# A change to a kernel

A Trainium2 kernel in raw Bass. Each change is traced through the code before it is run; then its result is given, and at the end why.

## The inputs

From the reference program:

~~~python
D_MODEL = 1024
BATCH = 1
SEQ = 256
DEPTH = 2
N_MEM = 256
D_MIX = D_MODEL
NSA_HEADS = 8
NSA_KV_HEADS = 2
NSA_GROUP = NSA_HEADS // NSA_KV_HEADS
HEAD_DIM = 64
D_NSA = NSA_HEADS * HEAD_DIM
D_KV = NSA_KV_HEADS * HEAD_DIM
ROT_DIM = HEAD_DIM // 4
ROPE_THETA = 500000.0
CMP_BLOCK = 32
CMP_STRIDE = 16
CMP_HIDDEN = 256
SEL_BLOCK = 64
SEL_TOPN = 16
WINDOW = 512
Q_BLOCK = 128
D_CONV = D_MIX // 4
CONV_WIDTH = 31
D_POOL = D_MIX // 4
POOL_WINDOWS = (2, 4, 8, 16)
POOL_GROUP = D_POOL // len(POOL_WINDOWS)
IN_SPLITS = (D_NSA,) + (D_KV,) * 6 + (3 * NSA_HEADS, D_CONV, D_CONV, D_POOL)
IN_OFFSETS = tuple(int(v) for v in np.cumsum(IN_SPLITS)[:-1])
D_IN = sum(IN_SPLITS)
XA_HEADS = 4
XA_HEAD_DIM = D_MODEL // XA_HEADS
PEER_HEADS = 8
PEER_KEYS = 128
PEER_EXPERTS = PEER_KEYS ** 2
PEER_QDIM = 256
PEER_HALF = PEER_QDIM // 2
PEER_TOPK = 16
TOKEN_CHUNK = 128
EPS = 1e-6
NEG = -1e30
FORCE = 1e4
kernel_name = 'hymba_style_nsa_conv_pool_peer_block'
~~~

The reference program's inputs, by name, type and shape:

~~~text
x: float32 [1, 256, 1024]
mem: float32 [1, 256, 1024]
positions: int32 [1, 256]
norm_mix_g: float32 [2, 1024]
w_in: float32 [2, 1024, 2072]
cmp_pe: float32 [2, 2, 32, 64]
cmp_w1: float32 [2, 2, 2048, 256]
cmp_w2: float32 [2, 2, 256, 64]
conv_w: float32 [2, 31, 256]
conv_b: float32 [2, 256]
conv_ln_g: float32 [2, 256]
conv_ln_b: float32 [2, 256]
conv_pw_w: float32 [2, 256, 256]
conv_pw_b: float32 [2, 256]
pool_w: float32 [2, 4, 64, 64]
pool_scale: float32 [2, 256]
w_out: float32 [2, 1024, 1024]
norm_xa_g: float32 [2, 1024]
norm_mem_g: float32 [2, 1024]
xa_wq: float32 [2, 1024, 1024]
xa_wkv: float32 [2, 1024, 2048]
xa_wo: float32 [2, 1024, 1024]
norm_ffn_g: float32 [2, 1024]
peer_wq: float32 [2, 1024, 2048]
peer_subkeys: float32 [2, 2, 128, 128]
peer_u: float32 [2, 16384, 1024]
peer_v: float32 [2, 16384, 1024]
final_g: float32 [1024]
~~~

## The kernel

This version passes the check below. Parts that the changes do not touch are left out, as marked.

~~~python
from contextlib import ExitStack
import math
import numpy as np
import concourse.bass as bass
from concourse import mybir
F32 = mybir.dt.float32
I32 = mybir.dt.int32
U32 = mybir.dt.uint32
ALU = mybir.AluOpType
ACT = mybir.ActivationFunctionType
AX = mybir.AxisListType
P = 128
D = 1024
KC = D // P
TILES = 2
S = TILES * P
DEPTH = 2
STAGES = DEPTH * TILES
N_MEM = 256
HEADS, KV_HEADS, HD = 8, 2, 64
CMP_BLOCK, CMP_STRIDE, CMP_HIDDEN = 32, 16, 256
N_CMP = (S - CMP_BLOCK) // CMP_STRIDE + 1
NC = 16
CONV_W = 31
HIST = CONV_W - 1
POOL_WINDOWS = (2, 4, 8, 16)
XH = 4
PH, PK, TOPK = 8, 128, 16
EXPERTS = PK * PK
PAIRS = PH * TOPK
EPS = 1e-6
NEG = -1e30
# ... lines 33 to 43 stand in the diff
ZW = 1536
SMALL = {}
# ... lines 46 to 76 left out
JOB_BLOCKS = {"AB": ["ab"], "ZQ": ["zq"], "ZK1": ["zk1"], "ZK2": ["zk2"], "HID": ["ck", "cv"], "WO0": ["wo0"],
              "WO1": ["wo1"], "XQ0": ["xq0"], "XQ1": ["xq1"], "XW0": ["xo0"], "XW1": ["xo1"], "PQ0": ["pq0"],
              "PQ1": ["pq1"], "PQ2": ["pq2"], "PQ3": ["pq3"], "MK0": ["mk0"], "MK2": ["mk1"], "MV0": ["mv0"],
# ... lines 80 to 86 stand in the diff
        "cmp_scores", "sel_scores", "cmp_probs", "conv3", "cmp_out", "sel_turn", "win_scores", "sel_out",
        "conv_norm", "win_turn", "conv_act", "conv_silu", "win_out", "small_branches", "mix_turn", "wo0", "wo1",
        "xa_norm", "xq0", "xq1", "xa_scores", "xa_turn", "xa_out", "xo0", "xo1", "ffn_norm", "pq0", "sub_scores0",
# ... lines 90 to 100 left out
FIRST_PLAN = ["mix_norm", "rope_tables", "ab", "conv_in", "zq", "mem_norm", "conv0", "zk1", "conv1", "mem_gain",
# ... lines 102 to 107 left out
              "gates0", "pq2", "sub_scores1", "pq3", "sub_scores2", "sub_scores3"]
LAST_PLAN = ["rank1", "rank_pairs1", "gates1", "look_up1", "rank2", "rank_pairs2", "gates2", "look_up2", "rank3",
# ... lines 110 to 129 stand in the diff
TURN_PARTS.append(2 * math.pi - sum(TURN_PARTS))
ROUNDER = 1.5 * 2 ** 23
SIGNALS = [
# ... lines 133 to 137 left out
    "rope_reduced", "zeroed", "routed",
    "scalar_step", "norm_squares", "norm_std", "x_normed", "z_copied", "gate_exp", "b_exp", "q_turned",
# ... lines 140 to 147 stand in the diff
    with ExitStack() as ctx:
        def sb(name, shape, dt=F32):
# ... lines 150 to 157 stand in the diff
        mem_t = sb("mem_t", [P, KC, N_MEM])
        xs = sb("xs", [P, TILES * D])
# ... lines 160 to 162 left out
        area3 = sb("area3", [P, 2048])
# ... lines 164 to 172 left out
        h_ffn = sb("h_ffn", [P, D])
        hc = sb("hc", [P, 2, HIST + P])
        conv = sb("conv", [P, 2, P])
        conv_u = sb("conv_u", [P, 2, P])
# ... lines 177 to 184 stand in the diff
        fixed = sb("fixed", [P, HEADS + TOPK + HALF + 2 * KC])
        head_mask, iota16, freqs = fixed[:, 0:8], fixed[:, 8:24], fixed[:, 24:32]
        gain_mem = fixed[:, 32:48]
        pos = sb("pos", [P, TILES], I32)
        cos_t = sb("cos_t", [P, TILES * 20 * HALF])
# ... lines 190 to 207 stand in the diff
        probs = area1[:, :].rearrange("p (h k) -> p h k", h=HEADS)
        x_probs = area1[:, 0:XH * N_MEM].rearrange("p (h k) -> p h k", h=XH)
        half_s = area1[:, :].rearrange("p (j n) -> p j n", j=16)
        cmp_in = area2[:, 0:1024].rearrange("p (k c n) -> p k c n", k=2, c=16)
        probs_t = area2[:, :].rearrange("p (h c t) -> p h c t", h=HEADS, c=2)
        xprobs_t = area2[:, 0:1024].rearrange("p (h c t) -> p h c t", h=XH, c=2)
# ... lines 214 to 219 stand in the diff
        o_sum, o_one = area3[:, 1024:1536], area3[:, 1536:2048]
        junk = h_t[:, :, :].rearrange("p c t -> p (c t)")
# ... lines 222 to 229 stand in the diff
        drained = [ctx.enter_context(nc.semaphore(f"bank_drained{j}")) for j in range(BANKS)]
        stage_sems = sorted(sem.num for sem in (*sems.values(), *w_landed, *filled, *drained))
        assert stage_sems[-1] - stage_sems[0] == len(stage_sems) - 1
        def small(name, lo=0, n=None):
            at, w = SMALL[name]
            return smalls[:, at + lo:at + (w if n is None else lo + n)]
        def tile_const(name, lo=0, n=None):
            at, w = TC[name]
            return tcon[:, at + lo:at + (w if n is None else lo + n)]
        def stage(dense, experts, mem_layer=None, first=False, last=False):
            plan = LAST_PLAN if last else FIRST_PLAN if first else PLAN if mem_layer is None else MEM_PLAN
            turns = {} if first else LAST_TURNS if last else TURNS if mem_layer is None else MEM_TURNS
# ... lines 242 to 246 left out
            slot = {n: i for i, n in enumerate(blocks)}
# ... lines 248 to 259 stand in the diff
                eng.wait_ge(filled[at[job] % BANKS], at[job] // BANKS + 1)
            def wait_drained(eng, job):
                eng.wait_ge(drained[at[job] % BANKS], at[job] // BANKS + 1)
            def drain(ins, job):
                ins.then_inc(drained[at[job] % BANKS], 1)
            def weights(name):
                return w_ring[:, slot[name] % RING, :].rearrange("p (c n) -> p c n", c=KC)
            class Steps:
                def __init__(self, eng, sem):
                    self.eng, self.sem, self.n = eng, sem, 0
                def mark(self, ins):
                    ins.then_inc(self.sem, 1)
                    self.n += 1
                def settle(self, back=0):
                    if self.n - back > 0:
                        self.eng.wait_ge(self.sem, self.n - back)
                def __call__(self, ins):
                    self.mark(ins)
                    self.settle()
            def batches(eng, batch, b0, b1):
# ... lines 280 to 304 stand in the diff
                    def load_tile_consts():
                        sp.dma_start(tcon[:, :], a["tile_consts"][bass.ds(tile, 1), :, :].rearrange(
                            "a p n -> (a p) n")).then_inc(sems["tile_consts_loaded"], 16)
                    if first:
                        sp.dma_start(xs[:, 0:D], a["x"][:, 0, :]).then_inc(sems["x_loaded"], 16)
                        sp.dma_start(ident[:, :], a["ident"]).then_inc(sems["ident_loaded"], 16)
# ... lines 311 to 313 left out
                    if dense is not None and not first:
# ... lines 315 to 321 stand in the diff
                            wait_filled(sp, last_use[blocks[i - RING]])
# ... lines 323 to 326 left out
                        if i == 1:
                            if first:
                                load_tile_consts()
                                sp.dma_start(fixed[:, :], a["fixed"]).then_inc(sems["fixed_loaded"], 16)
                                sp.dma_start(pos[:, :], a["positions"]).then_inc(sems["fixed_loaded"], 16)
                                sp.dma_start(mem_raw, a["mem"]).then_inc(sems["mem_loaded"], 16)
                                sp.dma_start(xs[:, D:2 * D], a["x"][:, 1, :]).then_inc(sems["x_later_loaded"], 16)
                            load_gain(a["ffn_gain"][bass.ds(layer, 1), :, :].rearrange("a p n -> (a p) n"))
                    if last:
                        load_gain(a["final_gain"])
                        for t in range(TILES):
                            sp.wait_ge(sems["out_ready"], t + 1)
                            sp.dma_start(a["out"][t * P:(t + 1) * P, :], xs[:, t * D:(t + 1) * D]).then_inc(
                                sems["out_stored"], 16)
                        sp.wait_ge(sems["out_stored"], 16 * TILES)
                @block.gpsimd
                def _(pool):
                    def stage_idx(source, half):
                        nc.gpsimd.tensor_copy(idx_batch[:, half * B:(half + 1) * B], source).then_inc(
                            sems["idx_staged"], 1)
                    def gather(b, half, staged):
# ... lines 348 to 376 stand in the diff
                            for k in range(QUARTER):
# ... lines 378 to 421 stand in the diff
                        norms[0] += 1
                        dve.wait_ge(sems["norm_squares"], norms[0])
                        v.tensor_scalar(st[:, 1:2], st[:, 0:1], 1.0 / D, EPS, ALU.mult, ALU.add).then_inc(
# ... lines 425 to 427 left out
                    def gain_rows(jobs2, gain):
                        for i, job in enumerate(jobs2):
                            wait_filled(dve, job)
                            ins = v.tensor_tensor(
                                h_t[:, 4 * i:4 * i + 4, :], bank_of(job)[:, :].rearrange("p (c t) -> p c t", c=4),
                                small(gain, 4 * i, 4).unsqueeze(2).to_broadcast([P, 4, P]), ALU.mult)
                            drain(ins, job)
                    def rope_tables():
                        pf = st[:, 64:66]
                        ang, tmp, turns = st[:, 8:24], st[:, 24:40], st[:, 40:56]
# ... lines 438 to 464 left out
                    def start():
                        if experts is not None:
                            experts_start()
                        if first:
# ... lines 469 to 474 stand in the diff
                        dve.wait_ge(sems["fixed_loaded"], 32)
                        dve.wait_ge(sems["x_later_loaded"], 16)
                    def mem_gain():
# ... lines 478 to 481 left out
                        v.tensor_tensor(mem_g, mem_t[:, :, :],
                                        gain_mem[:, mem_layer * KC:(mem_layer + 1) * KC].unsqueeze(2).to_broadcast(
                                            [P, KC, N_MEM]), ALU.mult).then_inc(sems["mem_gained"], 1)
                    def mix_norm():
# ... lines 486 to 489 left out
                    def conv_in():
# ... lines 491 to 496 left out
                        ins = v.tensor_tensor(hc[:, :, HIST:HIST + P],
                                              bank_of("AB")[:, 0:256].rearrange("p (g t) -> p g t", g=2),
                                              conv_e[:, :, :], ALU.mult)
                        drain(ins, "AB")
# ... lines 501 to 645 left out
                            sems["conv_silu"], 1)
# ... lines 647 to 702 left out
                    def rank_pairs(q):
                        cand, half_f, _, _, _ = quarter_of(q)
                        pairs = half_v[:, 4 * q:4 * q + 4, :].rearrange("p (h e) k -> p h e k", e=2)
# ... lines 706 to 716 left out
                    def look_up(q):
                        one_hot, half_f, pos_f, e_hi, top_q = quarter_of(q)
                        shape = [P, 2, TOPK, TOPK]
                        for e, (op, by) in enumerate(((ALU.logical_shift_right, 4), (ALU.bitwise_and, 15))):
# ... lines 721 to 726 left out
                            step(v.tensor_reduce((e_hi, pos_f)[e], one_hot, AX.X, ALU.add))
                        if q == 0:
# ... lines 729 to 743 stand in the diff
                        "mix_norm": mix_norm, "conv_in": conv_in, "conv0": lambda: conv_taps(taps[0], taps[1]),
                        "conv1": lambda: conv_taps(taps[1], taps[2]), "conv2": lambda: conv_taps(taps[2], taps[3]),
# ... lines 746 to 757 left out
                    for i in range(4):
                        steps[f"rank{i}"] = lambda i=i: rank_half(i)
# ... lines 760 to 766 stand in the diff
                        dve.wait_ge(sems["ffn_gain_loaded"], 16)
                        for t in range(TILES):
                            rows = xs[:, t * D:(t + 1) * D]
                            dve.wait_ge(sems["norm_squares"], t + 1)
                            v.tensor_scalar(st[:, 1:2], st[:, 0:1], 1.0 / D, EPS, ALU.mult, ALU.add).then_inc(
# ... lines 772 to 774 left out
                            v.scalar_tensor_tensor(out=rows, in0=rows, scalar=st[:, 3:4], in1=h_ffn[:, :],
                                                   op0=ALU.mult, op1=ALU.mult).then_inc(sems["out_ready"], 1)
                            dve.wait_ge(sems["out_ready"], t + 1)
                @block.scalar
# ... lines 779 to 792 stand in the diff
                        s.activation(squares, src, ACT.Square, accum_out=st[:, 0:1]).then_inc(sems["norm_squares"], 1)
                        act.wait_ge(sems["norm_var"], norms[0])
                        s.activation(st[:, 2:3], st[:, 1:2], ACT.Sqrt).then_inc(sems["norm_std"], 1)
                        act.wait_ge(sems["norm_rstd"], norms[0])
                        s.activation(out, src, ACT.Copy, scale=st[:, 3:4]).then_inc(sems["x_normed"], 1)
# ... lines 798 to 805 left out
                    def copy_bank(out, job, signal=None, func=ACT.Copy, cols=None, view=None, **kw):
# ... lines 807 to 811 left out
                        if signal:
                            wait_drained(act, job)
                            act.sem_inc(sems[signal], 1)
                    def c_t(n):
                        return lambda ap: ap.rearrange("p (c t) -> p c t", c=n)
                    def mem_kv(i):
                        if i < 4:
                            copy_bank(mem_k[:, 2 * i:2 * i + 2, :], f"MK{i}", "mem_k_ready", view=c_t(2))
                        else:
                            half = (i - 4) // 2
# ... lines 822 to 825 left out
                        s.activation(st[:, 8:24], st[:, 8:24], ACT.Sin).then_inc(sems["rope_sin"], 1)
# ... lines 827 to 833 stand in the diff
                    def mix_norm():
# ... lines 835 to 838 left out
                    def conv_in():
                        wait_filled(act, "AB")
                        s.activation(conv_e[:, :, :], bank_of("AB")[:, 256:512].rearrange("p (g t) -> p g t", g=2),
                                     ACT.Exp, scale=-1.0).then_inc(sems["b_exp"], 1)
                    def copy_z(i):
                        if i and experts is not None:
                            act.wait_ge(sems["routed"], i)
                        copy_bank(z[:, i * BLK:(i + 1) * BLK], ("ZQ", "ZK1", "ZK2")[i], "z_copied")
                    def turn_kv():
# ... lines 848 to 850 left out
                        s.activation(kv_n[:, bass.ds(tile * 256, 256)].rearrange("p (k d) -> p k d", k=2),
                                     z[:, ZC["vs"]:ZC["vs"] + 512].rearrange("p (k d) -> p k d", k=2)[:, :, 0:P],
                                     ACT.Copy).then_inc(sems["v_kept"], 1)
                        copy_bank(pool_m[:, :, :], "PM", "pool_mean", cols=256, view=c_t(2))
                        s.activation(pool_prev[:, :], z[:, ZC["pool"]:ZC["pool"] + 256], ACT.Copy).then_inc(
                            sems["pool_kept"], 1)
                    def cmp_hidden():
# ... lines 858 to 863 left out
                                     ACT.Copy).then_inc(sems["cmp_hidden"], 1)
# ... lines 865 to 945 left out
                    def start():
                        if last:
                            s.activation(junk, xs[:, 0:D], ACT.Square, accum_out=st[:, 0:1]).then_inc(
                                sems["norm_squares"], 1)
                    steps = {
# ... lines 951 to 953 left out
                        "branch_gates": lambda: copy_bank(gates[:, :], "GT", "gate_exp", func=ACT.Exp, cols=24,
                                                          scale=-1.0),
# ... lines 956 to 969 left out
                    for i in range(8):
                        steps[f"mem_kv{i}"] = lambda i=i: mem_kv(i)
                    for i in range(4):
# ... lines 973 to 979 stand in the diff
                                act.wait_ge(sems["experts_added"], 1)
                                act.wait_ge(sems["out_ready"], 1)
                                s.activation(junk, xs[:, D:2 * D], ACT.Square, accum_out=st[:, 0:1]).then_inc(
                                    sems["norm_squares"], 1)
                            act.wait_ge(sems["final_var"], t + 1)
# ... lines 985 to 999 stand in the diff
                        return bank_of(job)
                    def close_job(mm, job):
                        mm.then_inc(filled[at[job] % BANKS], 1)
# ... lines 1003 to 1005 left out
                    def turn(job, sources):
                        out = open_job(job)
                        for i, src in enumerate(sources):
                            mm = pe.transpose(out[:, i * P:(i + 1) * P], src, ident[:, :])
                        close_job(mm, job)
                    def product(out, pairs):
                        for i, (lhs, rhs) in enumerate(pairs):
                            mm = pe.matmul(out, lhs, rhs, start=(i == 0), stop=(i == len(pairs) - 1))
# ... lines 1014 to 1022 left out
                    def cols_product(job, w):
                        out = open_job(job)
                        for o in range(4):
                            mm = product(out[:, o * P:(o + 1) * P],
# ... lines 1027 to 1031 left out
                    def mem_kv(i):
# ... lines 1033 to 1035 left out
                        if i < 4:
                            job = f"MK{i}"
                            out = open_job(job)
                            for n in range(2):
                                o = 2 * k + n
                                mm = product(out[:, n * N_MEM:(n + 1) * N_MEM],
                                             [(w[:, c, o * P:(o + 1) * P], mem_g[:, c, :]) for c in range(KC)])
                        else:
                            job = f"MV{i - 4}"
                            mm = product(open_job(job)[:, :],
# ... lines 1046 to 1049 left out
                        for job in jobs2:
                            wait_drained(pe, job)
# ... lines 1052 to 1058 stand in the diff
                        tile_turned(["NT0", "NT1"])
# ... lines 1060 to 1065 left out
                    def turn_kv():
# ... lines 1067 to 1071 left out
                        for g in range(4):
                            dst = out[(g % 2) * 64:(g % 2) * 64 + 64, (g // 2) * P:(g // 2 + 1) * P]
                            mm = product(dst, [
# ... lines 1075 to 1077 left out
                    def cmp_hidden():
                        pe.wait_ge(sems["cmp_in_built"], 16)
                        out = open_job("HID")
                        for kind, name in enumerate(("ck", "cv")):
                            w = need_weights(name).rearrange("p c n -> p (c n)").rearrange("p (c n) -> p c n", c=16)
                            mm = product(out[0:32, kind * 256:(kind + 1) * 256],
# ... lines 1084 to 1093 left out
                        pe.wait_ge(sems["cmp_hidden"], 1)
# ... lines 1095 to 1162 left out
                        pe.wait_ge(sems["conv_silu"], 1)
# ... lines 1164 to 1191 left out
                    def xa_out():
# ... lines 1193 to 1195 left out
                        for i in range(2):
                            out = open_job(f"XO{i}")
                            for k in range(4):
                                o = 4 * i + k
                                mm = product(out[:, k * P:(k + 1) * P],
# ... lines 1201 to 1206 left out
                    def sub_scores(i):
# ... lines 1208 to 1210 left out
                        for k in range(4):
                            j = 4 * i + k
                            mm = product(out[:, k * P:(k + 1) * P], [(pq_t[:, j, :], subk[:, j % 2, :])])
# ... lines 1214 to 1221 stand in the diff
                    steps = {
                        "start": start, "mem_norm": mem_norm, "mix_norm": mix_norm,
# ... lines 1224 to 1237 left out
                        "xa_out": xa_out, "ffn_norm": lambda: tile_turned(["NF0", "NF1"]),
# ... lines 1239 to 1243 left out
                    for i in range(8):
                        steps[f"mem_kv{i}"] = lambda i=i: mem_kv(i)
# ... lines 1246 to 1255 stand in the diff
            stage(s + 1, s)
# ... lines 1257 to 1259 left out
def constants():
# ... lines 1261 to 1265 left out
    for tile in range(TILES):
        tok = tile * P + t
# ... lines 1268 to 1285 left out
def kernel(**inputs):
    import concourse.bacc as _bacc
    from concourse.bass_utils import run_bass_kernel_spmd as _run
    given = {n: np.asarray(v) for n, v in inputs.items()}
# ... lines 1290 to 1325 left out
    fixed = np.concatenate([
        head_mask, np.tile(np.arange(TOPK, dtype=np.float32), (P, 1)), np.tile(freqs, (P, 1)),
        given["norm_mem_g"].reshape(DEPTH, KC, P).transpose(2, 0, 1).reshape(P, DEPTH * KC)], 1)
    arrays = {
        "x": given["x"].reshape(TILES, P, D).transpose(1, 0, 2),
        "mem": given["mem"].reshape(2, P, D).transpose(1, 0, 2),
        "positions": given["positions"].reshape(TILES, P).T,
        "blocks": blocks, "smalls": smalls, "tile_consts": tile_consts,
# ... lines 1334 to 1340 stand in the diff
    for name, value in arrays.items():
        value = np.ascontiguousarray(value)
# ... lines 1343 to 1349 left out
~~~

## The check

Each version is built for the chip and then run in the instruction-level simulator with its race detector on. The run must end, and the outputs must be finite and agree with the reference within bounds. A version can fail by a data race, a semaphore race, a deadlock, NaN or inf, wrong values, a read of memory that it has not written, or a refusal by the build. The simulator fills memory that was never written with NaN and refuses most reads of bytes that still belong to an earlier tile.

## Change 1, to the kernel above

~~~diff
--- before.py
+++ after.py
@@ -33,11 +33,13 @@
 LOWEST = -3.0e38
 THETA, ROT = 500000.0, HD // 4
 HALF = ROT // 2
-B = 8
+B = 4
 NB = PAIRS // B
 QUARTER = NB // 4
-BPE = 5
-BDV = B - BPE
+PB = B // 2
+AHEAD = 2
+ROWS = AHEAD * B
+HT = P // 2
 BLK = 512
 RING = 2
 ZC = {"q": 0, "kc": 512, "vc": 640, "ks": 768, "vs": 896, "kw": 1024, "vw": 1152, "pool": 1280}
@@ -80,7 +82,7 @@
               "MV2": ["mv1"]}
 LAST_USE = {b: job for job, names in JOB_BLOCKS.items() for b in names}
 LAST_USE.update({"mk0": "MK1", "mk1": "MK3", "mv0": "MV1", "mv1": "MV3"})
-BANKS = 4
+BANKS = 6
 PLAN = ["rank1", "rank_pairs1", "look_up1", "gates1", "rank2", "mix_norm", "zq", "ab", "rank_pairs2", "gates2",
         "conv_in", "look_up2", "zk1", "zk2", "conv0", "rope", "branch_gates", "rank3", "turn_kv", "conv1",
         "rank_pairs3", "look_up3", "gates3", "cmp_in", "cmp_hidden", "cmp_hidden_turn", "conv2", "cmp_kv",
@@ -110,20 +112,20 @@
              "rank_pairs3", "gates3", "look_up3"]
 def turns(vector, tensor):
     return {"vector": vector, "scalar": vector, "tensor": tensor}
-TURNS = turns({"rank_pairs1": 1, "mix_norm": 1, "conv_in": 1, "cmp_hidden": 1, "conv2": 1, "cmp_scores": 1,
-               "sel_turn": 1, "win_scores": 1, "conv_act": 1, "xq0": 1, "xa_out": 1, "ffn_norm": 1, "pq0": 1,
-               "rank_pairs0": 1, "look_up0": 1},
-              {"start": 1, "ab": 1, "look_up3": 1, "conv2": 1, "sel_scores": 1, "sel_turn": 1, "conv_norm": 1,
-               "win_out": 1, "wo1": 1, "xa_scores": 1, "xo1": 1, "rank0": 1, "sub_scores1": 1, "sub_scores2": 1,
-               "look_up0": 1})
-MEM_TURNS = turns({"start": 1, "rank2": 1, "gates2": 1, "rank3": 1, "look_up3": 1, "cmp_scores": 1, "cmp_probs": 1,
-                   "conv_silu": 1, "win_turn": 1, "xq0": 1, "mem_gain": 1, "mem_kv3": 1, "xo1": 1, "pq2": 2},
-                  {"gates2": 1, "conv2": 1, "cmp_in": 1, "look_up3": 1, "cmp_hidden": 1, "cmp_probs": 1,
-                   "conv_silu": 1, "win_turn": 1, "wo1": 1, "xq1": 1, "mem_kv1": 1, "mem_kv3": 1, "sub_scores0": 1,
-                   "look_up0": 2})
-LAST_TURNS = turns({"start": 1, "rank1": 1, "rank2": 2, "rank3": 2, "rank_pairs3": 2, "gates3": 1, "look_up3": 6},
-                   {"start": 1, "rank1": 1, "look_up1": 1, "rank2": 1, "gates2": 1, "look_up2": 2, "rank_pairs3": 1,
-                    "gates3": 2, "look_up3": 5})
+TURNS = turns({"rank_pairs1": 2, "mix_norm": 2, "conv_in": 2, "cmp_hidden": 2, "conv2": 2, "cmp_scores": 2,
+               "sel_turn": 2, "win_scores": 2, "conv_act": 2, "xq0": 2, "xa_out": 2, "ffn_norm": 2, "pq0": 2,
+               "rank_pairs0": 2, "look_up0": 2},
+              {"start": 2, "ab": 2, "look_up3": 2, "conv2": 2, "sel_scores": 2, "sel_turn": 2, "conv_norm": 2,
+               "win_out": 2, "wo1": 2, "xa_scores": 2, "xo1": 2, "rank0": 2, "sub_scores1": 2, "sub_scores2": 2,
+               "look_up0": 2})
+MEM_TURNS = turns({"start": 2, "rank2": 2, "gates2": 2, "rank3": 2, "look_up3": 2, "cmp_scores": 2, "cmp_probs": 2,
+                   "conv_silu": 2, "win_turn": 2, "xq0": 2, "mem_gain": 2, "mem_kv3": 2, "xo1": 2, "pq2": 4},
+                  {"gates2": 2, "conv2": 2, "cmp_in": 2, "look_up3": 2, "cmp_hidden": 2, "cmp_probs": 2,
+                   "conv_silu": 2, "win_turn": 2, "wo1": 2, "xq1": 2, "mem_kv1": 2, "mem_kv3": 2, "sub_scores0": 2,
+                   "look_up0": 4})
+LAST_TURNS = turns({"start": 2, "rank1": 2, "rank2": 4, "rank3": 4, "rank_pairs3": 4, "gates3": 2, "look_up3": 12},
+                   {"start": 2, "rank1": 2, "look_up1": 2, "rank2": 2, "gates2": 2, "look_up2": 4, "rank_pairs3": 2,
+                    "gates3": 4, "look_up3": 10})
 TURN_PARTS = [6.25]
 for _bits in (10, 20):
     TURN_PARTS.append(round((2 * math.pi - sum(TURN_PARTS)) * 2 ** _bits) / 2 ** _bits)
@@ -140,8 +142,8 @@
     "k_turned", "v_kept", "pool_kept", "cmp_hidden", "cmp_exp", "cmp_turned", "sel_exp", "sel_turned", "win_exp",
     "win_turned", "pool_mean", "conv_std", "conv_exp", "cat_ready", "xq_ready", "xs_exp", "xs_turned", "xo_ready",
     "pq_ready", "pk_ready", "gate_exps", "mem_turned", "mem_k_ready", "mem_v_ready", "rope_sin",
-    "first_routed", "idx_staged", "gathers_issued", "h_taken", "u_free", "v_free_pe", "v_free_dv",
-    "gelu_done", "weights_done", "diag_done", "sum_zeroed", "experts_added", "out_ready",
+    "first_routed", "idx_staged", "gathers_issued", "h_taken", "dots_done", "slots_free",
+    "gelu_done", "weights_done", "diag_done", "experts_added", "out_ready",
     "final_var", "final_std",
 ]
 def build_program(nc, a):
@@ -150,8 +152,7 @@
             return ctx.enter_context(nc.sbuf_tensor(name, shape, dt))
         def psum(name, shape):
             return ctx.enter_context(nc.psum_tensor(name, shape, F32))
-        u_rows = sb("u_rows", [P, B, D])
-        v_rows = sb("v_rows", [P, B, D])
+        uv_rows = sb("uv_rows", [P, ROWS, 2, D])
         w_ring = sb("w_ring", [P, RING, KC * BLK])
         mem_k = sb("mem_k", [P, KC, N_MEM])
         mem_v = sb("mem_v", [P, 2, D])
@@ -177,8 +178,9 @@
         conv_e = sb("conv_e", [P, 2, P])
         smalls = sb("smalls", [P, N_SMALL])
         tcon = sb("tcon", [P, N_TC])
-        acc_dv = sb("acc_dv", [P, D])
-        diag = sb("diag", [P, 2 * BPE, P])
+        h_st = sb("h_st", [P, 2, D])
+        diag = sb("diag", [P, ROWS, HT])
+        ident_st = sb("ident_st", [P, HT])
         ident = sb("ident", [P, P])
         zero = sb("zero", [P, P])
         roots = sb("roots", [P, 3])
@@ -190,18 +192,18 @@
         sin_t = sb("sin_t", [P, TILES * 20 * HALF])
         gates = sb("gates", [P, 24])
         st = sb("st", [P, 96])
-        idx = sb("idx", [P, PAIRS], I32)
+        idx = sb("idx", [P, PAIRS // 2, 2], I32)
         idx_batch = sb("idx_batch", [P, 2 * B], I32)
         expert_base = sb("expert_base", [P, 1])
         gate = sb("gate", [P, PAIRS])
-        act_b = sb("act_b", [P, B])
-        gelu_b = sb("gelu_b", [P, B])
-        wgt_b = sb("wgt_b", [P, B])
+        gate_st = sb("gate_st", [P, PAIRS // 2, 2])
+        act_b = sb("act_b", [P, 2, B])
+        gelu_b = sb("gelu_b", [P, 2, B])
+        wgt_b = sb("wgt_b", [P, 2, B])
         half_i = sb("half_i", [P, 16, TOPK], U32)
         half_v = sb("half_v", [P, 16, TOPK])
         top_v = sb("top_v", [P, PH, TOPK])
         top_p = sb("top_p", [P, PH, TOPK], U32)
-        h_ps = psum("h_ps", [P, D])
         acc_pe = psum("acc_pe", [P, D])
         bank = [psum(f"bank{i}", [P, BLK]) for i in range(BANKS)]
         x_n = area2[:, 0:D]
@@ -214,6 +216,7 @@
         mem_g_area = area2[:, :].rearrange("p (c m) -> p c m", c=KC)
         pq_t = area2[:, :].rearrange("p (j t) -> p j t", j=16)
         z = area3[:, 0:ZW]
+        pool_m = area3[:, 0:256].rearrange("p (g t) -> p g t", g=2)
         xq_t = area3[:, 0:D].rearrange("p (c t) -> p c t", c=KC)
         hid_rows = area2[:, 1536:2048]
         hid_v = area2[:, 1024:1536].rearrange("p (c h n) -> p c h n", c=4, h=HEADS)
@@ -222,8 +225,7 @@
         cat_t = h_t
         rope_tmp = [area2[:, 1024 + 160 * i:1184 + 160 * i].rearrange("p (h d) -> p h d", h=20) for i in range(4)]
         xo_t = cat_t
-        u_landed = [ctx.enter_context(nc.semaphore(f"u_landed{j}")) for j in range(B)]
-        v_landed = [ctx.enter_context(nc.semaphore(f"v_landed{j}")) for j in range(B)]
+        landed = [ctx.enter_context(nc.semaphore(f"rows_landed{j}")) for j in range(ROWS)]
         sems = {n: ctx.enter_context(nc.semaphore(n)) for n in SIGNALS}
         w_landed = [ctx.enter_context(nc.semaphore(f"w_landed{j}")) for j in range(RING)]
         filled = [ctx.enter_context(nc.semaphore(f"bank_filled{j}")) for j in range(BANKS)]
@@ -248,12 +250,12 @@
             last_use = {b: LAST_USE[b] for b in blocks}
             loads_smalls = dense is not None and (first or mem_layer is None)
             etile = experts % TILES if experts is not None else None
-            mem_g = v_rows[:, 0:2, :].rearrange("p a (c m) -> p (a c) m", m=N_MEM) if first else mem_g_area
-            mem_raw = u_rows[:, 0:2, :]
+            mem_g = uv_rows[:, 1, :, :].rearrange("p a (c m) -> p (a c) m", m=N_MEM) if first else mem_g_area
+            mem_raw = uv_rows[:, 0, :, :]
             def ranked(q):
                 return q if q else 1 if first else 4
-            def landed(b):
-                return (experts * NB + b) * 16 + 16
+            def landed_by(turn):
+                return (experts * (NB // AHEAD) + turn) * 16 + 16
             def bank_of(job):
                 return bank[at[job] % BANKS]
             def wait_filled(eng, job):
@@ -280,25 +282,25 @@
                 b = b0
                 while b < b1:
                     pairs = (b1 - b) // 2
-                    if b > 0 and b % 2 == 0 and pairs > 1:
+                    if b % 2 == 0 and pairs > 1:
                         with eng.Fori(b // 2, b // 2 + pairs) as b2:
                             for k in range(2):
-                                batch(b2 * 2 + k, k)
+                                batch(b2 * 2 + k, k, b2)
                         b += 2 * pairs
                     else:
-                        batch(b, b % 2)
+                        batch(b, b % 2, b // 2)
                         b += 1
-            def run(eng, name, steps, batch):
+            def run(eng, name, steps, batch_run):
                 b = 0
                 for step_name in ["start"] + plan:
                     if step_name in steps:
                         steps[step_name]()
                     n = turns.get(name, {}).get(step_name, 0)
                     if n:
-                        batches(eng, batch, b, b + n)
+                        batch_run(b, b + n)
                         b += n
                 if experts is not None:
-                    batches(eng, batch, b, NB)
+                    batch_run(b, NB)
             with nc.Block(no_gpsimd_drain=not last) as block:
                 @block.sync
                 def _(sp):
@@ -315,7 +317,7 @@
                         load_tile_consts()
                     def load_gain(source):
                         if experts is not None:
-                            sp.wait_ge(sems["h_taken"], 1)
+                            sp.wait_ge(sems["h_taken"], 4)
                         sp.dma_start(h_ffn[:, :], source).then_inc(sems["ffn_gain_loaded"], 16)
                     for i, name in enumerate(blocks):
                         if i >= RING:
@@ -348,29 +350,18 @@
                         pool.wait_ge(sems["idx_staged"], staged)
                         pool.sem_inc(sems["gathers_issued"], 1)
                         for j in range(B):
-                            if b is not None:
-                                pool.wait_ge(sems["u_free"], b * B - B + j + 1)
+                            if b is not None and j % 2 == 0:
+                                pool.wait_ge(sems["slots_free"], b * PB + j // 2 + 1)
                                 pool.sem_inc(sems["gathers_issued"], 1)
                             row = idx_batch[:, half * B + j:half * B + j + 1].bitcast(U32)
                             nc.gpsimd.indirect_dma_start(
-                                u_rows[:, j, :], None, a["u"],
-                                bass.IndirectOffsetOnAxis(ap=row, axis=0)).then_inc(u_landed[j], 16)
-                        for j in range(B):
-                            if b is not None:
-                                if j < BPE:
-                                    pool.wait_ge(sems["v_free_pe"], (b + 1) * BPE + j + 1)
-                                else:
-                                    pool.wait_ge(sems["v_free_dv"], (b - 1) * BDV + j - BPE + 1)
-                                pool.sem_inc(sems["gathers_issued"], 1)
-                            row = idx_batch[:, half * B + j:half * B + j + 1].bitcast(U32)
-                            nc.gpsimd.indirect_dma_start(
-                                v_rows[:, j, :], None, a["v"],
-                                bass.IndirectOffsetOnAxis(ap=row, axis=0)).then_inc(v_landed[j], 16)
+                                uv_rows[:, half * B + j, :, :].rearrange("p a n -> p (a n)"), None, a["uv"],
+                                bass.IndirectOffsetOnAxis(ap=row, axis=0)).then_inc(landed[half * B + j], 16)
                     def next_batch(b, k):
-                        stage_idx(idx[:, bass.ds(b * B, B)], k % 2)
-                        gather(b, k % 2, b)
+                        stage_idx(idx[:, bass.ds(b * PB, PB), :].rearrange("p m x -> p (m x)"), k % 2)
+                        gather(b, k % 2, b - AHEAD + 1)
                     if experts is not None:
-                        for b in range(1, QUARTER):
+                        for b in range(AHEAD, QUARTER):
                             next_batch(b, b)
                         with pool.Fori(1, 4) as q:
                             pool.wait_ge(sems["routed"], q)
@@ -378,44 +369,46 @@
                                 next_batch(q * QUARTER + k, k)
                     if not last:
                         pool.wait_ge(sems["first_routed"], 1)
-                        stage_idx(idx[:, 0:B], 0)
-                        if experts is not None:
-                            gather(NB, 0, NB)
-                        else:
-                            gather(None, 0, 1)
+                        for k in range(AHEAD):
+                            stage_idx(idx[:, k * PB:(k + 1) * PB, :].rearrange("p m x -> p (m x)"), k)
+                            if experts is not None:
+                                gather(NB + k, k, NB - AHEAD + 1 + k)
+                            else:
+                                gather(None, k, 1 + k)
                 @block.vector
                 def _(dve):
                     v = nc.vector
                     step = Steps(dve, sems["vector_step"])
-                    def v_sums(b):
-                        for j in range(BPE, B):
-                            dve.wait_ge(v_landed[j], landed(b))
-                            v.scalar_tensor_tensor(out=acc_dv[:, :], in0=v_rows[:, j, :],
-                                                   scalar=wgt_b[:, j:j + 1], in1=acc_dv[:, :],
-                                                   op0=ALU.mult, op1=ALU.add).then_inc(sems["v_free_dv"], 1)
-                            dve.wait_ge(sems["v_free_dv"], b * BDV + j - BPE + 1)
-                    def expert_batch(b, half):
-                        if not (isinstance(b, int) and b == 0):
-                            v_sums(b - 1)
-                        for j in range(B):
-                            dve.wait_ge(u_landed[j], landed(b))
-                            v.tensor_tensor_reduce(u_rows[:, j, :], u_rows[:, j, :], h_ps[:, :], 1.0, 0.0,
-                                                   ALU.mult, ALU.add, act_b[:, j:j + 1]).then_inc(sems["u_free"], 1)
+                    def dots(b, half, turn, lo, hi):
+                        for j in range(lo, hi):
+                            dve.wait_ge(landed[half * B + j], landed_by(turn))
+                            u_row = uv_rows[:, half * B + j, 0, :]
+                            v.tensor_tensor_reduce(u_row, u_row, h_st[:, j % 2, :], 1.0, 0.0,
+                                                   ALU.mult, ALU.add, act_b[:, half, j:j + 1]).then_inc(
+                                                       sems["dots_done"], 1)
+                    def weigh(b, half):
                         dve.wait_ge(sems["gelu_done"], b + 1)
-                        v.tensor_tensor(wgt_b[:, :], gelu_b[:, :], gate[:, bass.ds(b * B, B)],
+                        v.tensor_tensor(wgt_b[:, half, :], gelu_b[:, half, :],
+                                        gate_st[:, bass.ds(b * PB, PB), :].rearrange("p m x -> p (m x)"),
                                         ALU.mult).then_inc(sems["weights_done"], 1)
-                        dve.wait_ge(sems["weights_done"], b + 1)
+                    def expert_batch(b, half, turn):
+                        dots(b, half, turn, 0, PB)
+                        weigh(b - 1, 1 - half)
+                        dots(b, half, turn, PB, B)
+                    def batch_run(b0, b1):
+                        dots(b0, b0 % 2, b0 // 2, 0, B)
+                        batches(dve, expert_batch, b0 + 1, b1)
+                        weigh(b1 - 1, (b1 - 1) % 2)
                     def experts_start():
-                        v.tensor_copy(h_ps[:, :], h_ffn[:, :]).then_inc(sems["h_taken"], 1)
-                        v.memset(acc_dv[:, :], 0.0).then_inc(sems["sum_zeroed"], 1)
-                        dve.wait_ge(sems["h_taken"], 1)
-                        dve.wait_ge(sems["sum_zeroed"], 1)
+                        for x in range(2):
+                            for r in range(2):
+                                v.tensor_copy(h_st[r * HT:(r + 1) * HT, x, :],
+                                              h_ffn[x * HT:(x + 1) * HT, :]).then_inc(sems["h_taken"], 1)
+                        dve.wait_ge(sems["h_taken"], 4)
                     def experts_end():
-                        v_sums(NB - 1)
-                        rows = xs[:, bass.ds(etile * D, D)]
-                        step(v.tensor_tensor(rows, rows, acc_dv[:, :], ALU.add))
-                        dve.wait_ge(sems["v_free_pe"], BPE * (NB + 2))
-                        v.tensor_tensor(rows, rows, acc_pe[:, :], ALU.add).then_inc(sems["experts_added"], 1)
+                        rows_x = xs[:, bass.ds(etile * D, D)]
+                        dve.wait_ge(sems["slots_free"], PB * (NB + AHEAD))
+                        v.tensor_tensor(rows_x, rows_x, acc_pe[:, :], ALU.add).then_inc(sems["experts_added"], 1)
                         dve.wait_ge(sems["experts_added"], 1)
                     norms = [0]
                     def norm_tail():
@@ -469,6 +462,8 @@
                             for area in (kv_t[:, :, :], kv_n[:, :], hc[:, :, :], pool_prev[:, :]):
                                 step.mark(v.memset(area, 0.0))
                             v.memset(zero[:, :], 0.0).then_inc(sems["zeroed"], 1)
+                            dve.wait_ge(sems["ident_loaded"], 16)
+                            step.mark(v.tensor_tensor(ident_st[:, :], ident[:, 0:HT], ident[:, HT:P], ALU.add))
                     def mem_norm():
                         norm_tail()
                         norm_tail()
@@ -729,15 +724,32 @@
                             step(v.tensor_copy(expert_base[:, :], small("first")))
                         step(v.tensor_scalar(e_hi, e_hi, float(PK), expert_base[:, :], ALU.mult, ALU.add))
                         if experts is not None and q == 0:
-                            dve.wait_ge(sems["idx_staged"], QUARTER - 1)
-                        v.tensor_tensor(idx[:, 32 * q:32 * q + 32].rearrange("p (h k) -> p h k", h=2), e_hi,
-                                        pos_f, ALU.add).then_inc(sems["routed" if q else "first_routed"], 1)
+                            dve.wait_ge(sems["idx_staged"], QUARTER - AHEAD)
+                        for x in range(2):
+                            for r in range(2):
+                                tok = slice(x * HT, (x + 1) * HT)
+                                ins = v.tensor_tensor(
+                                    idx[r * HT:(r + 1) * HT, 16 * q:16 * q + 16, x].rearrange("p (h k) -> p h k", h=2),
+                                    e_hi[tok].rearrange("p h (k r) -> p h k r", r=2)[:, :, :, r],
+                                    pos_f[tok].rearrange("p h (k r) -> p h k r", r=2)[:, :, :, r], ALU.add)
+                                if (x, r) != (1, 1):
+                                    step.mark(ins)
+                        step.settle()
+                        ins.then_inc(sems["routed" if q else "first_routed"], 1)
                     def expert_gates(q):
                         dve.wait_ge(sems["gate_exps"], ranked(q))
                         g3 = gate[:, 32 * q:32 * q + 32].rearrange("p (h k) -> p h k", h=2)
                         step(v.tensor_reduce(st[:, 76:78], g3, AX.X, ALU.add))
                         step(v.reciprocal(st[:, 78:80], st[:, 76:78]))
-                        step(v.tensor_tensor(g3, g3, st[:, 78:80].unsqueeze(2).to_broadcast([P, 2, TOPK]), ALU.mult))
+                        for x in range(2):
+                            for r in range(2):
+                                tok = slice(x * HT, (x + 1) * HT)
+                                step.mark(v.tensor_tensor(
+                                    gate_st[r * HT:(r + 1) * HT, 16 * q:16 * q + 16, x].rearrange(
+                                        "p (h k) -> p h k", h=2),
+                                    g3[tok].rearrange("p h (k r) -> p h k r", r=2)[:, :, :, r],
+                                    st[tok, 78:80].unsqueeze(2).to_broadcast([HT, 2, TOPK // 2]), ALU.mult))
+                        step.settle()
                     taps = [CONV_W * i // 4 for i in range(5)]
                     steps = {
                         "start": start, "rope_tables": rope_tables, "mem_norm": mem_norm, "mem_gain": mem_gain,
@@ -760,7 +772,7 @@
                         steps[f"rank_pairs{i}"] = lambda i=i: rank_pairs(i)
                         steps[f"look_up{i}"] = lambda i=i: look_up(i)
                         steps[f"gates{i}"] = lambda i=i: expert_gates(i)
-                    run(dve, "vector", steps, expert_batch)
+                    run(dve, "vector", steps, batch_run)
                     if experts is not None:
                         experts_end()
                     if last:
@@ -779,14 +791,16 @@
                 def _(act):
                     s = nc.scalar
                     step = Steps(act, sems["scalar_step"])
-                    def expert_batch(b, half):
-                        act.wait_ge(sems["u_free"], b * B + B)
-                        s.activation(gelu_b[:, :], act_b[:, :], ACT.Gelu_apprx_tanh).then_inc(sems["gelu_done"], 1)
+                    def expert_batch(b, half, turn):
+                        act.wait_ge(sems["dots_done"], b * B + B)
+                        s.activation(gelu_b[:, half, :], act_b[:, half, :], ACT.Gelu_apprx_tanh).then_inc(
+                            sems["gelu_done"], 1)
                         act.wait_ge(sems["weights_done"], b + 1)
-                        for j in range(BPE):
-                            act.wait_ge(sems["v_free_pe"], b * BPE + j + 1)
-                            s.activation(diag[:, half * BPE + j, :], ident[:, :], ACT.Copy,
-                                         scale=wgt_b[:, j:j + 1]).then_inc(sems["diag_done"], 1)
+                        for j in range(B):
+                            if j % 2 == 0:
+                                act.wait_ge(sems["slots_free"], b * PB + j // 2 + 1)
+                            s.activation(diag[:, half * B + j, :], ident_st[:, :], ACT.Copy,
+                                         scale=wgt_b[:, half, j:j + 1]).then_inc(sems["diag_done"], 1)
                     norms = [0]
                     def norm(src, out, squares):
                         norms[0] += 1
@@ -827,7 +841,7 @@
                     def mem_norm():
                         act.wait_ge(sems["mem_loaded"], 16)
                         for m in range(2):
-                            norm(mem_raw[:, m, :], mem_raw[:, m, :], v_rows[:, 2, :])
+                            norm(mem_raw[:, m, :], mem_raw[:, m, :], uv_rows[:, 2, 0, :])
                         for i in range(4):
                             copy_bank(mem_t[:, (i % 2) * 4:(i % 2) * 4 + 4, (i // 2) * P:(i // 2 + 1) * P],
                                       f"MT{i}", "mem_turned", view=c_t(4))
@@ -973,7 +987,7 @@
                         steps[f"pq{i}"] = lambda i=i: queries(i)
                         steps[f"gates{i}"] = lambda i=i: gate_exps(i)
                         steps[f"sub_scores{i}"] = lambda i=i: sub_scores(i)
-                    run(act, "scalar", steps, expert_batch)
+                    run(act, "scalar", steps, lambda b0, b1: batches(act, expert_batch, b0, b1))
                     if last:
                         for t in range(TILES):
                             if t == 1:
@@ -985,15 +999,16 @@
                             s.activation(st[:, 2:3], st[:, 1:2], ACT.Sqrt).then_inc(sems["final_std"], 1)
                 @block.tensor
                 def _(pe):
-                    def expert_batch(b, half):
-                        for j in range(BPE):
-                            pe.wait_ge(v_landed[j], landed(b))
-                            pe.wait_ge(sems["diag_done"], b * BPE + j + 1)
+                    def expert_batch(b, half, turn):
+                        for i in range(PB):
+                            pe.wait_ge(sems["diag_done"], b * B + 2 * i + 2)
                             for c in range(2):
-                                mm = pe.matmul(acc_pe[:, c * 512:(c + 1) * 512], diag[:, half * BPE + j, :],
-                                               v_rows[:, j, c * 512:(c + 1) * 512], start=False, stop=False,
-                                               skip_group_check=True)
-                            mm.then_inc(sems["v_free_pe"], 1)
+                                for x in range(2):
+                                    slot_x = half * B + 2 * i + x
+                                    mm = pe.matmul(acc_pe[x * HT:(x + 1) * HT, c * 512:(c + 1) * 512],
+                                                   diag[:, slot_x, :], uv_rows[:, slot_x, 1, c * 512:(c + 1) * 512],
+                                                   start=False, stop=False, skip_group_check=True)
+                            mm.then_inc(sems["slots_free"], 1)
                     def open_job(job):
                         if at[job] >= BANKS:
                             pe.wait_ge(drained[at[job] % BANKS], at[job] // BANKS)
@@ -1052,7 +1067,7 @@
                     def keep_warm():
                         pe.wait_ge(sems["ident_loaded"], 16)
                         for _ in range(16):
-                            pe.matmul(h_ps[:, 0:P], ident[:, :], ident[:, :], start=True, stop=True)
+                            pe.matmul(acc_pe[:, 0:P], ident[:, :], ident[:, :], start=True, stop=True)
                     def mix_norm():
                         if first:
                             pe.wait_ge(sems["ident_loaded"], 16)
@@ -1214,8 +1229,8 @@
                         close_job(mm, f"PK{i}")
                     def start():
                         if experts is not None:
-                            for _ in range(2 * BPE):
-                                pe.sem_inc(sems["v_free_pe"], 1)
+                            for _ in range(AHEAD * PB):
+                                pe.sem_inc(sems["slots_free"], 1)
                             for c in range(2):
                                 pe.matmul(acc_pe[:, c * 512:(c + 1) * 512], zero[:, :], xs[:, 0:512], start=True,
                                           stop=False, skip_group_check=True)
@@ -1246,10 +1261,9 @@
                     for i in range(4):
                         steps[f"pq{i}"] = lambda i=i: cols_product(f"PQ{i}", need_weights(f"pq{i}"))
                         steps[f"sub_scores{i}"] = lambda i=i: sub_scores(i)
-                    run(pe, "tensor", steps, expert_batch)
+                    run(pe, "tensor", steps, lambda b0, b1: batches(pe, expert_batch, b0, b1))
             nc.gpsimd.sem_clear(range(stage_sems[0], stage_sems[-1] + 1))
             nc.all_engine_barrier(sem_only=True)
-        pool_m = sb("pool_m", [P, 2, P])
         stage(0, None, mem_layer=0, first=True)
         stage(1, 0, mem_layer=1)
         with nc.Fori(1, STAGES - 1) as s:
@@ -1334,7 +1348,7 @@
         "ident": np.eye(P, dtype=np.float32), "fixed": fixed,
         "ffn_gain": np.tile(given["norm_ffn_g"][:, None, :], (1, P, 1)),
         "final_gain": np.tile(given["final_g"][None, :], (P, 1)),
-        "u": given["peer_u"].reshape(DEPTH * EXPERTS, D), "v": given["peer_v"].reshape(DEPTH * EXPERTS, D),
+        "uv": np.concatenate([given["peer_u"], given["peer_v"]], 2).reshape(DEPTH * EXPERTS, 2 * D),
     }
     nc = _bacc.Bacc("TRN2", target_bir_lowering=False, num_devices=1)
     args, sent = {}, {}
~~~

### Trace

1. Hunks in order.
- Constants: B=4, NB=32, QUARTER=8, PB=2, AHEAD=2, ROWS=8, HT=64; BANKS=6.
- All turn counts doubled.
- Signals: `dots_done`, `slots_free` replace five old ones.
- SBUF: `uv_rows` [P,8,2,D], `h_st`, `diag` [P,8,64], `ident_st`, `idx` [P,64,2], `gate_st`, two-half `act_b`/`gelu_b`/`wgt_b`; PSUM `h_ps` removed; `pool_m` aliases `area3[:, 0:256]`.
- `landed[0..7]`; `mem_raw`, `mem_g` in slots 0, 1; `landed_by(turn)`.
- `batches` passes a turn; `run` calls `batch_run`.
- SP waits `h_taken` 4.
- Pool: one gather per slot, waits `slots_free`; two batches ahead.
- Vector: `dots`, `weigh`, `h_st` copies, `ident_st`, four-part writes of `idx` and `gate_st`.
- Scalar: four `diag` copies a batch.
- PE: M=64 matmuls into `acc_pe`; `keep_warm` moves to `acc_pe`.
- Host: `uv` concatenated.

2. Space. PSUM: `acc_pe` 2 banks + 6 = 8, exactly full. SBUF per partition: rows 64 KiB as before; `h_st` +4096 B over `acc_dv`, `diag` −3072, `ident_st` +256, `gate_st` +512, small halves unchanged, `pool_m` −1024; net +768 B. The total cannot be formed, since allocations are left out.

3. Layout. Partition r·64+t, slot j=2m+x holds token x·64+t, expert 2k'+r. `dots` uses `h_st[:, j % 2, :]`, which holds `h_ffn[x*HT:(x+1)*HT]` on both partition halves. `ident_st[p, t]` is 1 where t = p mod 64, so the matmul adds partitions t and t+64 into `acc_pe[x*64+t]`. Each two-input vector instruction takes both inputs from the same `tok` slice. The `start=True` zero matmuls in PE `start` cover both banks on all 128 partitions, so the later `start=False` matmuls accumulate. The arithmetic agrees with the old code.

4. `slots_free`. It starts at 4; batch b, pair i brings it to 4+2b+i+1. `gather(b)` waits `b*PB + j//2 + 1`: b=2 waits 5, 6 (PE batch 0); b=17 waits 35, 36 (batch 15); b=33 waits 67, 68 (batch 31). The final value 4+64=68 equals `PB * (NB + AHEAD)`. PE's batch follows `diag_done`, which follows `weights_done`, `gelu_done`, `dots_done` and `landed`, so both halves of a slot have landed before PE reads and are free before the refill.

5. `landed`. Each slot gains 16 every second batch, 16 gathers per stage, never cleared. Stage 0 leaves 16 = `landed_by(0)` for experts=0; batch 31 has turn 15 and waits 256; the tail gathers give 272 = `landed_by(0)` for experts=1. Consistent.

6. Small buffers. `act_b[half]`: `weigh(b-2)` waits `gelu_done` b−1 before `dots(b)`. `gelu_b[half]`: scalar waited `weights_done` b−1 in batch b−2. `wgt_b[half]`: `weigh(b)` follows `dots(b)`, whose gather waited for PE batch b−2, which waited for that batch's `diag_done`; this chain also replaces the removed `dve.wait_ge(weights_done)`. Every vector turn table sums to 30, so the closing call is `batch_run(30, 32)`, never empty. `QUARTER - AHEAD` = 6 counts the stagings of batches 2 to 7.

7. `idx_batch`: is half b%2 free when `stage_idx` overwrites it? Its previous readers are the four indirect DMAs of batch b−2, through `row = idx_batch[:, half * B + j ...]`. In `next_batch` the copy comes first, `stage_idx(...)` and then `gather(...)`, so only the waits of `gather(b-1)` and earlier precede it.
- Old code: `gather(b-1)` waited `u_free`, `v_free_pe` and `v_free_dv` for batch b−2, each of which followed that batch's landed semaphores. Every DMA that read the half had completed.
- New code: `gather(b-1)` waits at most 2(b−1)+2 = 2b = 4+2(b−3)+2, which is PE batch b−3. Not all of batch b−2's gathers are known complete.
- First trip: stage 0 ends with `gather(None, 0, 1)` and `gather(None, 1, 2)`, in a block with `no_gpsimd_drain=True`, followed by a `sem_only` barrier; nobody in stage 0 waits `landed`. Stage 1's Pool block opens with `next_batch(2, 2)`, whose `tensor_copy` writes `idx_batch[:, 0:4]` with no wait between it and the DMAs of batch 0.
- b=3: half 1 is written after `slots_free` 6, batch 0 only; its readers belong to batch 1. b=17: preceded by 34, batch 14, readers batch 15. Tail b=32: preceded by 64, batch 29, readers batch 30.
The Trainium skill, "DMA: Bandwidth & Descriptors", gives the completion semaphore as the ordering an author has; queue placement is no substitute. At what moment a gather reads its indices, the Trainium skill does not say. On the printed lines a write follows a DMA's read of the same bytes with no semaphore between them, on every batch.

8. `routed`/`first_routed`. The (1,1) write is issued before `step.settle()`, and `then_inc` is attached to it, so the settle does not gate the signal. The Trainium skill, "PSUM — Partial Sum Buffer", calls the VectorE queue strict FIFO, which is an issue order and not a stated completion order. Pool's read of the first three `idx` parts is a possible race, already in stage 0.

9. Coupling of vector and PE turns. Old vector batch k needed PE batch k−2, through the Pool queue. New `dots(2k)` and `dots(2k+1)` need PE batches 2k−2 and 2k−1, one turn back, while the placements are merely doubled. In `MEM_TURNS` the vector turn after `rank2` now needs PE's turn after `gates2`; the one after `gates2` needs PE past `conv2`; batch 28 after `pq2` needs PE past `look_up0`. Any PE step in those gaps that waits on a later vector or scalar step closes a cycle. `MEM_PLAN` is left out, so this stays possible, and it would come after the first Pool copy of stage 1.

10. `pool_m` now shares bytes with the q columns of `z`; the readers of q and the waits in `copy_bank` are left out. `ident_st` is marked on `vector_step` in stage 0 and first read in stage 1, after later settles and the barrier. `keep_warm`'s data in `acc_pe` is overwritten by the zero matmuls.

11. Weighing. Counts, layout and PSUM use close. The unordered overwrite of `idx_batch` (step 7) exists on every schedule and is reached at the first Pool instruction of stage 1. Step 8, if flagged, is earlier and of the same kind. The deadlock of step 9 is possible, rests on unseen lines and would be met later. The forecast is a data race on `idx_batch`; deadlock is the next most likely outcome if the index read counts as finished at issue.

Verdict before the run: it fails with a data race (chance of passing: 14 in 100).

### Result

The version failed with a data race.

~~~text
RaceCondition: Single-core race (core 0)
WRITE(idx_batch) without proper synchronization with prior op READ(idx_batch) that updates rows_landed0 to 16, but this WRITE only waited on rows_landed0 >= 0.
Prior Instruction I-107 :  PL DMACopy out=[dt.float32@uv_rows_set:[[16384, 128], [1, 2048]]] in=[dt.float32@uv_in_set:[[2048, 32768], [1, 2048]], dt.uint32@idx_batch_set:[[8, 128], [1, 1]], R[Pool_last_index_105]] queue=qPoolDynamic mode=Copy oob_is_err=True cce_op=AluOpType.bypass single_packet=False ant_dge_precooked=False  update:S[rows_landed0]+=16
Current Instruction I-1797 :  PL TensorCopy out=[dt.int32@idx_batch_set:[[8, 128], [1, 4]]] in=[dt.int32@idx_set+8:[[128, 128], [1, 4]]]  update:S[idx_staged]++1
~~~

## Trying a fix

Step 7 found this. I-107 is stage 0's gather through `idx_batch[:, 0:1]`, signalling `rows_landed0` at 16; I-1797 is the copy for b=2, from `idx` element 8. The repair must make every `stage_idx` overwrite wait for its half's four gathers, tail included.

~~~diff
--- before.py
+++ after.py
@@ -344,5 +344,8 @@
                 @block.gpsimd
                 def _(pool):
-                    def stage_idx(source, half):
+                    def stage_idx(source, half, turn):
+                        if turn is not None:
+                            for j in range(B):
+                                pool.wait_ge(landed[half * B + j], landed_by(turn))
                         nc.gpsimd.tensor_copy(idx_batch[:, half * B:(half + 1) * B], source).then_inc(
                             sems["idx_staged"], 1)
@@ -358,18 +361,19 @@
                                 uv_rows[:, half * B + j, :, :].rearrange("p a n -> p (a n)"), None, a["uv"],
                                 bass.IndirectOffsetOnAxis(ap=row, axis=0)).then_inc(landed[half * B + j], 16)
-                    def next_batch(b, k):
-                        stage_idx(idx[:, bass.ds(b * PB, PB), :].rearrange("p m x -> p (m x)"), k % 2)
+                    def next_batch(b, k, turn):
+                        stage_idx(idx[:, bass.ds(b * PB, PB), :].rearrange("p m x -> p (m x)"), k % 2, turn)
                         gather(b, k % 2, b - AHEAD + 1)
                     if experts is not None:
                         for b in range(AHEAD, QUARTER):
-                            next_batch(b, b)
+                            next_batch(b, b, b // AHEAD - 1)
                         with pool.Fori(1, 4) as q:
                             pool.wait_ge(sems["routed"], q)
                             for k in range(QUARTER):
-                                next_batch(q * QUARTER + k, k)
+                                next_batch(q * QUARTER + k, k, q * (QUARTER // AHEAD) + k // AHEAD - 1)
                     if not last:
                         pool.wait_ge(sems["first_routed"], 1)
                         for k in range(AHEAD):
-                            stage_idx(idx[:, k * PB:(k + 1) * PB, :].rearrange("p m x -> p (m x)"), k)
+                            stage_idx(idx[:, k * PB:(k + 1) * PB, :].rearrange("p m x -> p (m x)"), k,
+                                      None if experts is None else NB // AHEAD - 1)
                             if experts is not None:
                                 gather(NB + k, k, NB - AHEAD + 1 + k)
~~~

Batch 2 waits for 16 on slots 0 to 3, batch 8 for turn 3, and the tail for turn 15, always the half's previous gathers. Those gathers are already issued, so the waits add no cycle, and the next increments follow them. No space is added. The remaining risks are the unseen turn placements of step 9, which may deadlock, and the `routed` signal of step 8, although stage 0's copies passed it. Chance of passing: 66 in 100.

The patched version passed the check.

The run confirms the waits on `landed`, tail included; it was in the simulator, not on a chip. The patch cures the fault and keeps the two-batch prefetch. It gives up copying a half's indices before the rows of batch b−2 have landed; the gather of batch b waits for more than that anyway. The forecast's "unseen turn placements" is wrong: `MEM_TURNS` is printed, and `MEM_PLAN` is what is left out.

## Why change 1 failed

The rule comes from the message: a gather's read of its indices counts as finished only at the gather's completion, so a later write of those indices has to follow that completion, in this kernel by its semaphore, directly or through a chain. Before the change the waits of `gather(b-1)` on `u_free`, `v_free_pe` and `v_free_dv` supplied such a chain. Whether the early overwrite does harm on a chip is not settled here.

The trace in hindsight. Step 7 decided it; its counts 6, 34 and 64 recount correctly. It is false at "only the waits of `gather(b-1)` and earlier precede it": the wait on `routed` also precedes the copies for b = 8, 16 and 24, and the wait on `first_routed` precedes the tail copies. Neither wait stands before the copy for b=2, which is the one reported. Step 2 is false at "net +768 B": `idx_batch` shrank from 64 to 32 B and was omitted, so the net of the listed changes is +736 B. Step 1 is false at "replace five old ones": the diff removes four signals, `u_free`, `v_free_pe`, `v_free_dv` and `sum_zeroed`.

The patched version keeps the `routed`/`first_routed` signal of step 8, the turn tables of step 9 and the `pool_m` alias of step 10. The simulator accepts all three, which settles nothing about the chip. Steps 9 and 10 rested on left-out lines (`MEM_PLAN`, the readers of q, the waits in `copy_bank`). The message settles step 11's doubt for the checker: the index read is not finished at issue.

To carry over. When a change deepens the prefetch of indirect gathers, recount the ring of the index staging buffer as well as the data slots. The copy that reuses an index part must follow the completion of the gathers that last read it, the first batch after a stage boundary included.
